# A change to a kernel

A Trainium2 kernel in raw Bass. Each change is traced through the code before it is run; then its result is given, and at the end why.

## The inputs

From the reference program:

~~~python
D_MODEL = 1024
BATCH = 1
SEQ = 256
DEPTH = 2
GRID_W = 64
CTX_LEN = 256
Q_BLOCK = 128
ROPE_BASE = 10000.0
EPS = 1e-6
MLA_HEADS = 8
MLA_NOPE = 64
MLA_ROPE = 32
MLA_QK = MLA_NOPE + MLA_ROPE
MLA_V = 64
MLA_Q_RANK = 384
MLA_KV_RANK = 256
GQA_HEADS = 8
GQA_KV_HEADS = 2
GQA_GROUP = GQA_HEADS // GQA_KV_HEADS
GQA_DIM = 64
FOUR_GROUPS = 4
FOUR_GROUP_DIM = 128
FOUR_WIDTH = FOUR_GROUPS * FOUR_GROUP_DIM
D_FF = 2816
CONV_W = 3
N_BRANCH = 3
KV_COLS = MLA_KV_RANK + MLA_ROPE + 2 * GQA_KV_HEADS * GQA_DIM
Q_COLS = MLA_Q_RANK + GQA_HEADS * GQA_DIM
FOUR_START = KV_COLS + Q_COLS
GATE_START = FOUR_START + FOUR_WIDTH
IN_COLS = GATE_START + N_BRANCH * D_MODEL
A_HEADS = 8
A_HEAD_DIM = 64
A_WIDTH = A_HEADS * A_HEAD_DIM
DILATED_PATTERNS = ((128, 1), (512, 4), (2048, 16))
A_HALF_STEPS = 64
A_BLOCK = 64
REL_BUCKETS = 32
REL_MAX_DISTANCE = 1024
B_HEADS = 4
B_KEY_DIM = 128
B_VAL_DIM = 256
B_K_WIDTH = B_HEADS * B_KEY_DIM
B_V_WIDTH = B_HEADS * B_VAL_DIM
CHUNK = 32
def setup_inputs(seed=0):
    out = dict(first_inputs(seed))
    for name, value in second_inputs(seed + 1).items():
        if name != "x":
            out[name + "_2"] = value
    return out
def setup_inputs(seed=0):
    import zlib
    import numpy as np
    out = dict(_drawn_inputs(seed))
    spreads = {}
    factors = {'ctx': 2.968,
     'b_mod': 3.808,
     'g_norm1': 8.0,
     'g_norm2': 6.056,
     'g_cq': 8.0,
     'g_ckv': 8.0,
     'g_qn_mla': 8.0,
     'g_kn_mla': 8.0,
     'g_qn_gqa': 8.0,
     'g_kn_gqa': 8.0,
     'conv_b': 8.0,
     'gla_gate_up_2': 2.674,
     'gla_gate_bias_2': 7.741,
     'gla_norm_2': 28.764,
     'hgrn_lower_bounds_2': 8.0,
     'hgrn_norm_2': 25.542,
     'rel_bias_2': 8.0}
    for name, (base, spread) in spreads.items():
        noise = np.random.default_rng([zlib.crc32(name.encode()), seed]).standard_normal(out[name].shape)
        drawn = base * np.exp(spread * noise) if base else spread * noise
        out[name] = __import__('jax').numpy.asarray(drawn.astype(out[name].dtype))
    for name, factor in factors.items():
        out[name] = (out[name] * factor).astype(out[name].dtype)
    return out
~~~

## The kernel

This version passes the check below. Parts that the changes do not touch are left out, as marked.

~~~python
from contextlib import ExitStack
import concourse.bass as bass
import numpy as np
from concourse import mybir
F32 = mybir.dt.float32
F32R = mybir.dt.float32r
U32 = mybir.dt.uint32
ALU = mybir.AluOpType
ACT = mybir.ActivationFunctionType
AX = mybir.AxisListType
P = 128
D = 1024
KD = D // P
SEQ = 256
DEPTH = 2
EPS = 1e-6
LN_EPS = 1e-5
HEADS = 8
# ... lines 19 to 26 left out
D_FF = 2816
KF = D_FF // P
MOD = 6 * D
MOD_TILES = MOD // P
# ... lines 31 to 34 left out
B_HEADS, B_KEY, B_VAL = 4, 128, 256
GATE_RANK = 16
MIX = A_WIDTH + B_HEADS * B_VAL
KM = MIX // P
AT_QA, AT_KA, AT_VA, AT_QB, AT_KB, AT_VB = 0, 512, 1024, 1536, 2048, 2560
AT_LR, AT_GATE_AB = 3584, 3616
C_HEADS, C_DIM = 12, 128
# ... lines 42 to 44 left out
CHUNK = 32
CHUNKS = SEQ // CHUNK
DEEPNORM_ALPHA = (2 * DEPTH) ** 0.25
DIFFS = 2 * SEQ - 1
BUCKETS = 32
MASKED = -1e30
RING = 2
PAIRS = 2
MERGE_ROWS = 18
SLOT = MERGE_ROWS * P
COLS = 256
CHUNK8 = KD * COLS
# ... lines 57 to 71 stand in the diff
        self.turn, self.made, self.reads = 0, 0, [0] * GEMM_BANKS
        self.loop = None
# ... lines 74 to 86 left out
    def enter(self, i, banks, events):
        per = [0] * GEMM_BANKS
        for j in range(banks):
            per[(self.turn + j) % GEMM_BANKS] += 1
        self.loop = (i, events, per, self.made, list(self.reads))
    def leave(self, times):
        _, events, per, made, reads = self.loop
        assert self.made - made == events and [a - b for a, b in zip(self.reads, reads)] == per
        self.made = made + times * events
        self.reads = [r + times * p for r, p in zip(reads, per)]
        self.loop = None
class Tally:
    def __init__(self, sem):
        self.sem, self.n, self.loop = sem, 0, None
    def next(self, by=1):
        self.n += by
        return self.now()
# ... lines 104 to 106 left out
    def enter(self, i, per):
        self.loop = (i, per, self.n)
    def leave(self, times):
        _, per, n = self.loop
        assert self.n - n == per, (self.n - n, per)
        self.n, self.loop = n + times * per, None
# ... lines 113 to 115 left out
    def next(self, loads=1):
        s = self.n % RING
        self.n += 1
        return s, self.landed[s].next(16 * loads)
    def enter(self, i, loads):
        per = [0] * RING
        for j, k in enumerate(loads):
            per[(self.n + j) % RING] += 16 * k
        [t.enter(i, p) for t, p in zip(self.landed, per)]
        self.body = len(loads)
    def leave(self, times):
        [t.leave(times) for t in self.landed]
        self.n += self.body * (times - 1)
# ... lines 129 to 136 left out
def two_block_kernel(nc, a, out):
    ctx = ExitStack()
    with ctx:
        def sb(name, shape, dt=F32):
            return ctx.enter_context(nc.sbuf_tensor(name, shape, dt))
        def sem(name):
            return ctx.enter_context(nc.semaphore(name))
        pb = [ctx.enter_context(nc.psum_tensor(f"bank{i}", [P, 512], F32)) for i in range(8)]
        x_tok = sb("x_tok", [P, 4, D])
        ident = sb("ident", [P, P])
# ... lines 147 to 153 stand in the diff
        mod_gain = sb("mod_gain", [P, DEPTH, 2, KD, 2])
        eps = sb("eps", [P, 4])
        small = sb("small", [P, 96])
        lbv = sb("lbv", [P, 3, C_HEADS])
        SIZES = (RING * SLOT, 2 * PAIRS * SLOT, 2 * KD * 512, 24448)
        RAW, SPLIT, ACTS, X = (sum(SIZES[:i]) for i in range(4))
# ... lines 160 to 168 left out
        def rows(n, at, words):
            start, region = [r for r in regions if r[0] <= at][-1]
            return region[0:n, at - start:at - start + words]
        def view(at, *shape):
            return shaped(rows(P, at, int(np.prod(shape))), shape)
# ... lines 174 to 179 left out
        raw_w = view(RAW, RING, SLOT)
        w_co, w_fi = parts("weights", SPLIT, PAIRS, SLOT)
        hT = parts("normed", ACTS, KD, 512)
# ... lines 183 to 189 stand in the diff
        rel_sb = rows(BUCKETS, X + 20608, HEADS)
        lncount_sb = rows(HEADS, X + 20624, DIFFS)
# ... lines 192 to 218 left out
        mT_parts = parts("ffn_mid", X, KF, SEQ)
        m_sum = view(X + 14336, 2, SEQ)
# ... lines 221 to 223 left out
        sgT = view(ACTS + 4096, KM, SEQ)
# ... lines 225 to 236 left out
        qbT, kbT = view(X + 17920, 4, SEQ), view(X + 18944, 4, SEQ)
        vb = view(X + 19968, 2, D)
# ... lines 239 to 245 stand in the diff
        s_sb = view(X + 13312, 2, SEQ)
        pr2, prT2 = view(X + 13824, 2, SEQ), view(X + 14336, 2, SEQ)
# ... lines 248 to 251 left out
        gate_dram = nc.dram_tensor("gate_rows", [2 * DEPTH, 2 * KD, P], F32, kind="Internal").ap()
        diff_dram = nc.dram_tensor("bias_by_distance", [HEADS, DIFFS], F32, kind="Internal").ap()
        first_loaded = sem("first_loaded")
        x_loaded, loaded = sem("x_loaded"), sem("loaded")
        landed = [sem(f"weights_landed{i}") for i in range(RING)]
        coarse_ready, fine_ready = sem("coarse_ready"), sem("fine_ready")
        gemm_done = sem("gemm_done")
# ... lines 259 to 264 stand in the diff
        h_coarse, h_ready, act_coarse = sem("h_coarse"), sem("h_ready"), sem("act_coarse")
        ukv_loaded, uq_loaded, dft_loaded = sem("ukv_loaded"), sem("uq_loaded"), sem("dft_loaded")
        raw_ready, sq_ready, ssh_ready = sem("raw_ready"), sem("sq_ready"), sem("ssh_ready")
        rsh_ready, nrm_ready = sem("rsh_ready"), sem("nrm_ready")
        scores_done, max_done, exp_done = sem("scores_done"), sem("max_done"), sem("exp_done")
        pT_done, pT_copied, biased = sem("pT_done"), sem("pT_copied"), sem("biased")
        conv_mid, silu_done, m_done = sem("conv_mid"), sem("silu_done"), sem("m_done")
        bias_loaded, up_cleared, up_loaded = sem("bias_loaded"), sem("up_cleared"), sem("up_loaded")
        tri_loaded, ln_loaded, ln_root = sem("tri_loaded"), sem("ln_loaded"), sem("ln_root")
        abs_ready, lng_ready, gate_ready = sem("abs_ready"), sem("lng_ready"), sem("gate_ready")
        d_ready, exps_ready = sem("d_ready"), sem("exps_ready")
        qe_ready, kd_ready, qd_ready = sem("qe_ready"), sem("kd_ready"), sem("qd_ready")
        scan_read, o_sq, y_ready = sem("scan_read"), sem("o_sq"), sem("y_ready")
        f_ready, lb_ready, lb_diff = sem("f_ready"), sem("lb_ready"), sem("lb_diff")
        out_saved = sem("out_saved")
# ... lines 280 to 287 left out
        def _(pe):
# ... lines 289 to 306 left out
            def begin():
                b = u.bank()
                if u.loop is not None or u.reads[b] > 1:
                    pe.wait_ge(bank_read[b], u.reads_now(b, 1))
                return pb[b]
            def end(mm):
                mm.then_inc(gemm_done, 1)
                u.event()
            def evacuated(reads=None):
                for b in range(GEMM_BANKS):
                    if u.reads[b]:
                        pe.wait_ge(bank_read[b], u.reads_now(b) if reads is None else reads[b])
            def seen_next(s, by=1):
                pe.wait_ge(s, seen[s].next(by))
            def enter_loop(i, units, events, loads, split):
                u.enter(i, units, events)
                ring.enter(i, loads)
                fine.enter(i, len(loads) if split else 0)
# ... lines 325 to 332 left out
            def transposes(ins, parts_in=P, width=P):
                ps = begin()
                for j, blk in enumerate(ins):
                    w = blk.shape[1]
                    mm = nc.tensor.transpose(ps[0:w, j * width:j * width + parts_in], blk, ident[0:parts_in, 0:parts_in])
                end(mm)
# ... lines 339 to 363 left out
            def mod_product():
                w = weights()[:, 0:CHUNK8].rearrange("p (k n) -> p k n", k=KD)
                ps = begin()
                for k in range(KD):
                    mm = nc.tensor.matmul(ps[0:2, 0:COLS], sil_c[:, k, :], w[:, k, :], start=(k == 0), stop=(k == KD - 1))
                end(mm)
                release()
# ... lines 371 to 379 left out
            def norm(nt):
                for t in range(nt):
                    seen_next(xn_ready)
                    for half in range(2):
                        transposes([xn[:, t % 2, k * P:(k + 1) * P] for k in range(4 * half, 4 * half + 4)])
                pe.wait_ge(h_ready, seen[h_ready].next(nt))
# ... lines 386 to 446 left out
            def heads_loop(heads, score, value, p_sb, pT_sb, kt0, nkt, scores_read, fill, fills):
                base = seen[scores_read].n
                seen[scores_read].next(heads)
                for i in range(heads + 3):
# ... lines 451 to 465 left out
                    if i >= 3:
                        J = seen[pT_copied].next()
# ... lines 468 to 552 left out
            def ffn_down(l):
# ... lines 554 to 556 left out
                with pe.Fori(0, D // COLS) as i:
                    enter_loop(i, nt, 3 + nt, [1] * 4, split)
                    k0 = 0
                    for part, rows in enumerate(DOWN_ROWS):
# ... lines 561 to 577 left out
                        if not split:
                            release()
                        k0 += rows
# ... lines 581 to 599 stand in the diff
                norm(4)
                project(l)
# ... lines 602 to 609 left out
                mix_out(l)
# ... lines 611 to 619 stand in the diff
            def features():
                w = split_weights(KD, COLS)
                for j in range(2):
                    feature_product(w, KD, j * P, xT, SEQ)
# ... lines 624 to 675 left out
            def mixer_out(ys):
                pe.wait_ge(y_ready, seen[y_ready].next(ys))
                for _ in range(D // COLS):
                    for part in range(2):
# ... lines 680 to 682 left out
                        for t in range(2):
                            mm = token_rows(accs[t][:, 0:COLS], y2T, OUT_ROWS * part, t, w, OUT_ROWS, COLS, part == 0, part == 1)
                            if part == 1:
# ... lines 686 to 698 stand in the diff
            for t in range(2):
                heads_loop(HEADS,
                           lambda h: (qaT[(h % 2) * 64:(h % 2) * 64 + 64, h // 2, t * P:(t + 1) * P],
                                      kaT[(h % 2) * 64:(h % 2) * 64 + 64, h // 2, :]),
                           lambda h, kt: va[:, kt, h * 64:h * 64 + 64], pr2, prT2, 0, 2, biased,
# ... lines 704 to 714 stand in the diff
                v = vb[:, :, grp * 512:(grp + 1) * 512]
                for d in range(2):
                    scored = scan_scores(d)
                    chained = scan_states(d, B_VAL, v, scored)
                    if grp == 0:
                        features()
# ... lines 721 to 727 stand in the diff
            features()
# ... lines 729 to 744 left out
        def _(act):
            u = Units()
            ring = Ring(landed)
            coarse = Tally(coarse_ready)
            done = Tally(act_done)
# ... lines 750 to 778 stand in the diff
                b = u.bank()
                act.wait_ge(gemm_done, u.event())
                return b, pb[b]
            def skip(n=1):
                for _ in range(n):
                    u.bank()
                    u.event()
            def read(ins, b):
                ins.then_inc(bank_read[b], 1)
            def step(ins):
                ins.then_inc(act_done, 1)
                done.next()
            def settle():
                act.wait_ge(act_done, done.now())
            def evacuated():
                for b in range(GEMM_BANKS):
                    if u.reads[b]:
                        act.wait_ge(bank_read[b], u.reads_now(b))
            def seen_next(s, by=1):
                act.wait_ge(s, seen[s].next(by))
            def copy_out(dst, m=P, n=512):
                b, ps = take()
                read(nc.scalar.copy(dst, ps[0:m, 0:n]), b)
            def split(size, loads=1):
# ... lines 803 to 808 left out
            def coarse_of(dst):
                b, ps = take()
                n = dst.shape[1] * dst.shape[2]
                nc.scalar.copy(dst, ps[:, 0:n].rearrange("p (k t) -> p k t", k=dst.shape[1])).then_inc(act_coarse, 1)
            mod_chunks = [0]
            def mod_chunk(last=False):
                if mod_chunks[0]:
                    skip()
                if not last:
# ... lines 818 to 829 stand in the diff
                    if t >= 2:
                        act.wait_ge(h_ready, before + t - 1)
                    b, ps = take()
                    for k in range(4):
                        m = nc.scalar.activation(affine[:, t % 2, k, :], ps[:, k * P:(k + 1) * P], ACT.Identity,
                                                 scale=mod_gain[:, l, second, k, t // 2:t // 2 + 1],
                                                 bias=mod_t[:, l, 3 * KD * second + k, t // 2:t // 2 + 1])
# ... lines 837 to 932 left out
            def heads_loop(heads, p_sb, pT_sb, nk, s_in, fill, fills):
                made = []
                for i in range(heads + 2):
                    if i < heads:
                        J = sent[exp_done].next()
# ... lines 938 to 943 left out
                    if i >= 2:
                        J = sent[pT_copied].next()
# ... lines 946 to 1017 left out
            def ffn_down(l):
                nt = items_of(l)
# ... lines 1020 to 1032 left out
                u.enter(0, nt, 3 + nt)
                [u.event() for _ in range(3)]
                skip(nt)
# ... lines 1036 to 1059 stand in the diff
                project(l)
                act.wait_ge(diff_saved, 16)
# ... lines 1062 to 1072 left out
                act.wait_ge(x_done, updates)
# ... lines 1074 to 1078 left out
            def turn_x():
                for t in range(2):
                    for half in range(2):
                        coarse_of(xT[0][:, 4 * half:4 * half + 4, t * P:(t + 1) * P])
            def features(func, dst, scale=1.0, following=CHUNK8):
                split(following)
                for j in range(2):
                    b, ps = take()
                    read(nc.scalar.activation(dst(j), ps[:, 0:SEQ], func, scale=scale), b)
# ... lines 1088 to 1132 left out
            def layer_norm():
                for t in range(2):
                    seen_next(ln_root)
                    nc.scalar.activation(small[:, 80 + t:81 + t], small[:, 73 + 2 * t:74 + 2 * t], ACT.Sqrt,
                                         bias=eps[:, 3:4]).then_inc(roots_ready, 1)
            turn_x()
            split(CHUNK8)
            copy_out(lrT, 2 * GATE_RANK, SEQ)
            for dst in (qaT, kaT):
                for c in range(2):
# ... lines 1143 to 1150 stand in the diff
                filled[0] += 1
                if c < 2:
                    features(ACT.Copy, lambda j: qbT[:, 2 * c + j, :], scale=B_KEY ** -0.5)
# ... lines 1154 to 1157 left out
                filled[0] += 1
                tokens(vb[:, :, c * COLS:(c + 1) * COLS])
# ... lines 1160 to 1176 stand in the diff
            seen[y_ready].next(2)
            for grp in range(2):
# ... lines 1179 to 1230 left out
        def _(dve):
# ... lines 1232 to 1238 left out
            def take():
                b = u.bank()
                dve.wait_ge(gemm_done, u.event())
                return b, pb[b]
            def skip(n=1):
                for _ in range(n):
                    u.bank()
                    u.event()
            def read(ins, b):
                ins.then_inc(bank_read[b], 1)
            def step(ins):
                ins.then_inc(dve_done, 1)
                done.next()
            def settle():
                dve.wait_ge(dve_done, done.now())
            def link(ins):
                step(ins)
                settle()
            def evacuated():
                for b in range(GEMM_BANKS):
                    if u.reads[b]:
                        dve.wait_ge(bank_read[b], u.reads_now(b))
            def seen_next(s, by=1):
                dve.wait_ge(s, seen[s].next(by))
            def copy_out(dst, m=P, n=512):
                b, ps = take()
                read(nc.vector.tensor_copy(dst, ps[0:m, 0:n]), b)
            def fine(size):
                s, p = slots[0] % RING, coarse.n % PAIRS
                slots[0] += 1
                dve.wait_ge(coarse_ready, coarse.next())
                nc.vector.tensor_tensor(w_fi[:, p, 0:size], raw_w[:, s, 0:size], w_co[:, p, 0:size].bitcast(F32),
                                        ALU.subtract).then_inc(fine_ready, 1)
# ... lines 1272 to 1277 left out
            def split_here(parts, src):
                link(nc.vector.tensor_copy(parts[0], src))
                return nc.vector.tensor_tensor(parts[1], src, parts[0].bitcast(F32), ALU.subtract)
            def later():
                b = u.bank()
                return b, u.event()
# ... lines 1284 to 1286 left out
            def mod_out(unit, l, c, n):
                b, ps = made(unit)
                at = slice(2 * c, 2 * (c + n))
                bias = cols[:, 5, l * MOD_TILES + 2 * c:l * MOD_TILES + 2 * (c + n)]
                bias = bias.rearrange("p (m s) -> p m s", s=1).to_broadcast([P, 2 * n, 2])
                read(nc.vector.tensor_tensor(mod_t[:, l, at, :], ps[:, 0:4 * n].rearrange("p (m s) -> p m s", s=2), bias, ALU.add), b)
# ... lines 1293 to 1297 left out
            def mod_chunk(units=None, last=False):
# ... lines 1299 to 1311 left out
            def norm(l, second, nt):
# ... lines 1313 to 1315 left out
                for t in range(nt):
                    if t >= 2:
# ... lines 1318 to 1323 stand in the diff
            def norm_out(l, t, second, used):
                skip()
                b, ps = take()
# ... lines 1327 to 1339 left out
                nc.vector.tensor_tensor(hT[1][:, :, at], affine[:, t % 2, :, :], hT[0][:, :, at].bitcast(F32),
                                        ALU.subtract).then_inc(h_ready, 1)
# ... lines 1342 to 1384 left out
            def heads_prep(l):
# ... lines 1386 to 1429 left out
                products = [later() for _ in range(2)]
                chunk = None
# ... lines 1432 to 1442 stand in the diff
                    skip(2)
                    if l == 0:
                        chunks.append(mod_units())
                    sums_of(0, kind)
                    finish(0, kind, t)
                    if chunks:
                        mod_chunk(chunks[0])
                        chunk = chunks[1]
# ... lines 1451 to 1460 left out
            def heads_loop(heads, nk, dst, bias, fill, fills):
                for i in range(heads + 3):
                    if i < heads:
                        n_max[0] += 1
                        J = n_max[0]
# ... lines 1466 to 1477 left out
                    if i >= 3:
                        b, ps = take()
                        J = n_max[0] - 3 if i < heads else n_max[0] - (heads + 2 - i)
# ... lines 1481 to 1535 left out
            def ffn_up(l):
# ... lines 1537 to 1550 left out
                def pair(f, last=False):
# ... lines 1552 to 1556 left out
                    for j in range(2):
                        b = taps(f + j + KF, conv_v, j)
                        dve.wait_ge(bank_read[b], u.reads_now(b))
                        seen_next(silu_done)
                        gated = (conv_s[:, j, 0:n], conv_v[:, j, 0:n])
# ... lines 1562 to 1575 stand in the diff
                    for p in range(2):
                        pair(i * 4 + 2 * p)
# ... lines 1578 to 1581 left out
            def ffn_down(l):
                nt = items_of(l)
                split = l == DEPTH - 1
                dve.wait_ge(gates_loaded, 16 * GATE_LOADS[2 * l + 1])
                with dve.Fori(0, D // COLS) as i:
# ... lines 1587 to 1596 left out
                    for c in (u, coarse):
                        c.leave(D // COLS)
                n_x[0] += (D // COLS - 1) * nt
                slots[0] += 4 * (D // COLS - 1) if split else 4 * (D // COLS)
# ... lines 1601 to 1617 stand in the diff
            dve.wait_ge(loaded, 16 * OTHER_LOADS)
# ... lines 1619 to 1625 stand in the diff
                if l == 0:
                    dve.wait_ge(diff_saved, 16)
# ... lines 1628 to 1640 left out
                dve.wait_ge(x_done, n_x[0])
# ... lines 1642 to 1650 left out
            def turn_x():
                for t in range(2):
                    for half in range(2):
                        fine_of(xT, 4 * half, 4, t * P, P)
            def chunk(following=CHUNK8, units=2):
                fine(following)
                skip(units)
# ... lines 1658 to 1720 left out
            def mixer_out(following):
                for c in range(D // COLS):
# ... lines 1723 to 1726 left out
                    elif following:
                        fine(following)
                    for t in range(2):
                        b, ps = take()
# ... lines 1731 to 1744 stand in the diff
                    link(nc.vector.tensor_scalar(xs, xs, small[:, 72 + 2 * t:73 + 2 * t], small[:, 82 + t:83 + t],
                                                 ALU.subtract, ALU.mult))
                    link(nc.vector.tensor_tensor(xs, xs, lnb[:, 0, :], ALU.mult))
# ... lines 1748 to 1755 stand in the diff
                b, ps = take()
                read(nc.vector.tensor_tensor(ya, ps[:, :].rearrange("p (k t) -> p k t", k=4), sgT[:, 0:4, t * P:(t + 1) * P],
# ... lines 1758 to 1776 stand in the diff
            for _ in range(2):
                chunk()
# ... lines 1779 to 1862 left out
        def _(pool):
            loads = [0]
            def load(dst, src):
                pool.dma_start(dst, src).then_inc(loaded, 16)
                loads[0] += 1
# ... lines 1868 to 1882 stand in the diff
            load(dft_d[:, :, :], a["c_dft_d"].rearrange("p (s n) -> p s n", s=2))
            load(rope_m[:, :, :, :], a["c_rope_m"].rearrange("(t p) (s n) -> p t s n", p=P, s=2))
# ... lines 1885 to 1889 left out
            updates = 0
            heads = 0
            for l in range(DEPTH):
                if l:
                    pool.wait_ge(x_done, updates)
# ... lines 1895 to 1903 left out
                if l == 0:
                    pool.wait_ge(mod_ready, 2)
                    pool.dma_start(gate_dram.rearrange("c r n -> r c n"),
                                   gate_rows.rearrange("r (c n) -> r c n", c=2 * DEPTH)).then_inc(gates_saved, 16)
                    pool.wait_ge(gates_saved, 16)
                def gates(use):
                    for s in range(items_of(l) // 2):
                        src = bass.AP(gate_dram.tensor, (2 * l + use) * 2 * D + s * P, [[0, P], [2 * P, KD], [1, P]])
                        pool.dma_start(gate_b[:, s, :].rearrange("p (k n) -> p k n", k=KD), src).then_inc(gates_loaded, 16)
                pool.wait_ge(y_ready, KD * (l + 1))
                gates(0)
# ... lines 1915 to 1920 stand in the diff
                src = bass.AP(diff_dram.tensor, t * P, [[1, P], [DIFFS, HEADS], [1, SEQ]])
                pool.wait_ge(diff_saved, 16)
                pool.dma_start(biasH[:, t, :, :], src).then_inc(bias_loaded, 16)
            pool.wait_ge(up_cleared, 1)
            for d in range(2):
                pool.dma_start(up_sb[d * GATE_RANK:(d + 1) * GATE_RANK, d, :], a["gla_gate_up_2"][0, d]).then_inc(up_loaded, 16)
# ... lines 1927 to 1932 left out
            def scan(d, q, k):
                run, _, last, _ = decay[d]
                pool.wait_ge(exps_ready, n_exps[0] + 2)
                nc.gpsimd.tensor_tensor(last, last, k, ALU.mult).then_inc(kd_ready, 1)
# ... lines 1937 to 1952 left out
        def _(sp):
            n = [0]
            kinds = {"mm": gemm_done, "fine": fine_ready}
            def load(pieces):
                if n[0] >= RING:
                    kind, v = slot_release[n[0] - RING]
                    sp.wait_ge(kinds[kind], v)
                fill(n[0] % RING, pieces)
                n[0] += 1
            def fill(s, pieces):
                at = 0
                for src in pieces:
                    k, w = src.shape[1], src.shape[2]
                    sp.dma_start(raw_w[:, s, at:at + k * w].rearrange("p (k n) -> p k n", k=k), src).then_inc(landed[s], 16)
                    at += k * w
            def stream(times, slots, pieces_of):
# ... lines 1969 to 1977 left out
                n[0] += slots * (times - 1)
            def chunks(w, start, end):
# ... lines 1980 to 1986 stand in the diff
                w_o, w_up, w_down = kview(a["w_o"][l]), kview(a["w_up"][l]), kview(a["w_down"][l])
                chunks(w_in, 0, AT_GATE)
# ... lines 1989 to 2030 left out
    norm = 1.0 / np.sqrt(SEQ * P)
# ... lines 2032 to 2041 left out
    half, exact = BUCKETS // 2, BUCKETS // 4
# ... lines 2043 to 2079 left out
~~~

## The check

Each version is built for the chip and then run in the instruction-level simulator with its race detector on. The run must end, and the outputs must be finite and agree with the reference within bounds. A version can fail by a data race, a semaphore race, a deadlock, NaN or inf, wrong values, a read of memory that it has not written, or a refusal by the build. The simulator fills memory that was never written with NaN and refuses most reads of bytes that still belong to an earlier tile. The race detector takes semaphore waits and drains, with what follows from them, as order. Queue order serves between TensorE's matmuls and transposes, except in the row-tile case below; on another engine it does not order a compute instruction's write after an earlier compute instruction's read, whatever the distance. It also counts as data races, when nothing orders them, two engines on one PSUM bank and 32-partition quadrant, reads included; two matmuls from different row tiles of one tiling mode into one bank and quadrant; and two Pool instructions in which different Q7 cores both read or both write the same 16 partitions, the cores being counted from each operand's start partition. A wait on an engine's compute instruction covers its earlier compute instructions. Most reads of SBUF or PSUM bytes last written under another tensor's name are refused, padding included.

## Change 1, to the kernel above

~~~diff
--- before.py
+++ after.py
@@ -57,15 +57,15 @@
 DOWN_ROWS = (6, 6, 5, 5)
 OUT_ROWS = 6
 GEMM_BANKS = 4
-SHEET_ROWS = [109, 88, 109, 88, 68, DEPTH * MOD_TILES]
+SHEET_ROWS = [109, 88, 109, 88, 52, DEPTH * MOD_TILES, 2 * KD]
 T_TAP0, T_TAP1, T_G1, T_G2, T_CKV, T_CQ = 0, 44, 88, 96, 104, 106
 T_TAP2, T_CONVB = 0, 44
-T_GATE_BIAS, T_GLA, T_HGRN, T_LB, T_C = 0, 8, 16, 28, 52
-FIRST_SHEETS, OTHER_SHEETS = (4, 5, 0, 1), (2, 3)
+T_GATE_BIAS, T_GLA, T_HGRN, T_LB = 0, 8, 16, 28
+C_SHEET = len(SHEET_ROWS) - 1
 FIRST_MOD = 2 * D // COLS
 MOD_CHUNKS = MOD // COLS
 MOD_FILLS = (1, 3, 6, 8, 11, 13)
-FIRST_LOADS, OTHER_LOADS = 16, 22
+FIRST_LOADS, OTHER_LOADS = 3, 35
 X_UPDATES = 48
 class Units:
     def __init__(self):
@@ -147,7 +147,7 @@
         dft_d = sb("dft_d", [P, 2, P])
         rope_m = sb("rope_m", [P, 2, 2, ROPE // 2])
         rope_g = sb("rope_g", [P, 2, 2, GQA_DIM // 2])
-        cols = sb("cols", [P, 6, P])
+        cols = sb("cols", [P, len(SHEET_ROWS), P])
         g_rows = sb("g_rows", [P, DEPTH, 320])
         sil_c = sb("sil_c", [P, KD, 2])
         mod_t = sb("mod_t", [P, DEPTH, MOD_TILES, 2])
@@ -183,7 +183,7 @@
         squares = view(X, 4 * D)
         xn = view(X + 8192, 2, D)
         affine = view(X + 10240, 2, KD, P)
-        sheets = view(X + 16000, 6, P)
+        sheets = view(X + 16000, len(SHEET_ROWS), P)
         first_rows = rows(2, X + 8192, 2 * D)
         mod_row = rows(2, X + 24192, COLS)
         onehot_sb = rows(BUCKETS, X + 20096, DIFFS)
@@ -239,7 +239,7 @@
         gate_ab = view(X + 22016, 2, 4, SEQ)
         lrT = rows(2 * GATE_RANK, X + 24064, SEQ)
         up_sb = shaped(rows(2 * GATE_RANK, X + 16384, 2 * 512), (2, 512))
-        zt = view(X + 6144, D)
+        zt = view(X + 1024, D)
         biasH = view(X + 6144, 2, HEADS, SEQ)
         qaT, kaT = view(X + 10240, 4, SEQ), view(X + 11264, 4, SEQ)
         va = view(X + 12288, 2, 512)
@@ -259,6 +259,7 @@
         bank_read = [sem(f"bank_read{i}") for i in range(GEMM_BANKS)]
         dve_done, act_done = sem("dve_done"), sem("act_done")
         silu_ready, diff_ready, diff_saved = sem("silu_ready"), sem("diff_ready"), sem("diff_saved")
+        mid_ready, mid_coarse = sem("mid_ready"), sem("mid_coarse")
         mod_ready, gates_saved, gates_loaded = sem("mod_ready"), sem("gates_saved"), sem("gates_loaded")
         x_done = sem("x_done")
         roots_ready, xn_ready = sem("roots_ready"), sem("xn_ready")
@@ -581,19 +582,15 @@
                     leave_loop(D // COLS)
             seen[m_done].next()
             pe.wait_ge(first_loaded, 16 * FIRST_LOADS)
-            for s in FIRST_SHEETS:
+            transposes([sheets[0:2 * KD, C_SHEET, :]], parts_in=2 * KD)
+            pe.wait_ge(silu_ready, 1)
+            for _ in range(FIRST_MOD):
+                mod_product()
+            pe.wait_ge(loaded, 16 * OTHER_LOADS)
+            for s in range(C_SHEET):
                 transposes([sheets[0:SHEET_ROWS[s], s, :]], parts_in=SHEET_ROWS[s])
-            pe.wait_ge(silu_ready, 1)
-            with pe.Fori(0, FIRST_MOD // RING) as i:
-                enter_loop(i, RING, RING, [1] * RING, False)
-                for _ in range(RING):
-                    mod_product()
-                leave_loop(FIRST_MOD // RING)
             evacuated()
             transposes([first_rows[:, m * P:(m + 1) * P] for m in range(2 * FIRST_MOD)], parts_in=2, width=2)
-            pe.wait_ge(loaded, 16 * OTHER_LOADS)
-            for s in OTHER_SHEETS:
-                transposes([sheets[0:SHEET_ROWS[s], s, :]], parts_in=SHEET_ROWS[s])
             ps = begin()
             end(nc.tensor.matmul(ps[0:HEADS, 0:DIFFS], rel_sb, onehot_sb, start=True, stop=True))
             for l in range(DEPTH):
@@ -611,9 +608,9 @@
                 norm(items_of(l))
                 ffn_up(l)
                 ffn_down(l)
-            def turn_x(updates):
-                pe.wait_ge(x_done, updates)
+            def turn_x(*updates):
                 for t in range(2):
+                    pe.wait_ge(x_done, updates[t])
                     for half in range(2):
                         transposes([x_tok[:, t, k * P:(k + 1) * P] for k in range(4 * half, 4 * half + 4)])
                 evacuated()
@@ -686,13 +683,18 @@
                                 end(mm)
                         if part == 0:
                             end(mm)
-            turn_x(X_UPDATES)
+            turn_x(X_UPDATES, X_UPDATES)
             w = split_weights(KD, P)
             feature_product(w, KD, 0, xT, SEQ)
             for _ in range(4):
                 features()
             for _ in range(2):
                 tokens()
+            pe.wait_ge(up_loaded, 32)
+            for d in range(2):
+                for h in range(B_HEADS):
+                    ps = begin()
+                    end(nc.tensor.matmul(ps[:, 0:SEQ], up_sb[:, d, h * P:(h + 1) * P], lrT, start=True, stop=True))
             for _ in range(2):
                 features()
             evacuated()
@@ -704,11 +706,6 @@
                            features if t == 0 else tokens, AB_FILLS)
                 evacuated()
                 transposes([oa[:, t, k * P:(k + 1) * P] for k in range(4)])
-            pe.wait_ge(up_loaded, 32)
-            for d in range(2):
-                for h in range(B_HEADS):
-                    ps = begin()
-                    end(nc.tensor.matmul(ps[:, 0:SEQ], up_sb[:, d, h * P:(h + 1) * P], lrT, start=True, stop=True))
             for _ in range(2):
                 features()
             for grp in range(2):
@@ -721,7 +718,7 @@
                     scan_out(d, B_VAL, v, pb[6:8], chained)
                 scan_norm(B_VAL)
             mixer_out(2 + 2)
-            turn_x(X_UPDATES + 2)
+            turn_x(X_UPDATES + 1, X_UPDATES + 2)
             for _ in range(3):
                 features()
             tokens()
@@ -750,29 +747,9 @@
             seen = {s: Tally(s) for s in (x_done, h_ready, raw_ready, ssh_ready, max_done, pT_done, m_done, lng_ready,
                                           f_ready, d_ready, scan_read, ln_root, y_ready, nrm_ready)}
             sent = {s: Tally(s) for s in (exp_done, pT_copied)}
-            loads = [0]
-            def load(dst, src):
-                act.dma_start(dst, src).then_inc(first_loaded, 16)
-                loads[0] += 1
-            def rows(sheet, at, ap, n):
-                load(sheets[at:at + n, sheet, :], ap.rearrange("(k p) -> k p", p=P))
-            rows(4, T_C, a["c"][0], KD)
-            rows(4, T_C + KD, a["c_ctx"], KD)
-            load(ident[:, :], a["c_ident"])
-            rows(4, T_GATE_BIAS, a["gla_gate_bias_2"].rearrange("e d n -> (e d n)"), 8)
-            rows(4, T_GLA, a["gla_norm_2"][0], 8)
-            rows(4, T_HGRN, a["hgrn_norm_2"][0], C_HEADS)
-            rows(4, T_LB, a["hgrn_lower_bounds_2"].rearrange("e n -> (e n)"), 2 * C_HEADS)
-            rows(5, 0, a["b_mod"].rearrange("l n -> (l n)"), DEPTH * MOD_TILES)
-            rows(1, T_TAP2, a["conv_w"][0, 2], 2 * KF)
-            rows(1, T_CONVB, a["conv_b"][0], 2 * KF)
-            rows(0, T_TAP0, a["conv_w"][0, 0], 2 * KF)
-            rows(0, T_TAP1, a["conv_w"][0, 1], 2 * KF)
-            rows(0, T_G1, a["g_norm1"][0], KD)
-            rows(0, T_G2, a["g_norm2"][0], KD)
-            rows(0, T_CKV, a["g_ckv"][0], 2)
-            rows(0, T_CQ, a["g_cq"][0], 3)
-            assert loads[0] == FIRST_LOADS, loads
+            act.dma_start(sheets[0:KD, C_SHEET, :], a["c"][0].rearrange("(k p) -> k p", p=P)).then_inc(first_loaded, 16)
+            act.dma_start(sheets[KD:2 * KD, C_SHEET, :], a["c_ctx"].rearrange("(k p) -> k p", p=P)).then_inc(first_loaded, 16)
+            act.dma_start(ident[:, :], a["c_ident"]).then_inc(first_loaded, 16)
             act.dma_start(x_tok[:, 0:2, :], a["x"][0].rearrange("(t p) d -> p t d", p=P)).then_inc(x_loaded, 16)
             act.dma_start(x_tok[:, 2:4, :], a["ctx"][0].rearrange("(t p) d -> p t d", p=P)).then_inc(x_loaded, 16)
             def take():
@@ -818,12 +795,17 @@
                     ring.next()
                     skip()
                     mod_chunks[0] += 1
-            def norm(l, second, nt):
+            def squares_of_x(nt):
                 for t in range(nt):
                     step(nc.scalar.activation(squares[:, t * D:(t + 1) * D], x_tok[:, t, :], ACT.Square, accum_out=small[:, t:t + 1]))
+            def norm(l, second, nt):
+                if l or second:
+                    squares_of_x(nt)
                 settle()
                 nc.scalar.activation(small[:, 4:4 + nt], small[:, 0:nt], ACT.Sqrt, scale=1.0 / D,
                                      bias=eps[:, 0:1]).then_inc(roots_ready, 1)
+                if not second:
+                    split(CHUNK8)
                 act.wait_ge(mod_ready, 1 if l == second == 0 else 2)
                 before = seen[h_ready].n
                 for t in range(nt):
@@ -1036,24 +1018,19 @@
                 u.leave(D // COLS)
                 [ring.next() for _ in range(4 * (D // COLS))]
             seen[m_done].next()
-            for s in FIRST_SHEETS:
+            copy_out(cols[:, C_SHEET, 0:2 * KD], n=2 * KD)
+            evacuated()
+            nc.scalar.activation(sil_c[:, :, :], cols[:, C_SHEET, 0:2 * KD].rearrange("p (s k) -> p k s", s=2),
+                                 ACT.Silu).then_inc(silu_ready, 1)
+            act.wait_ge(x_loaded, 32)
+            squares_of_x(4)
+            skip(FIRST_MOD)
+            [ring.next() for _ in range(FIRST_MOD)]
+            for s in range(C_SHEET):
                 copy_out(cols[:, s, 0:SHEET_ROWS[s]], n=SHEET_ROWS[s])
-                if s == 4:
-                    evacuated()
-                    nc.scalar.activation(sil_c[:, :, :], cols[:, 4, T_C:T_C + 2 * KD].rearrange("p (s k) -> p k s", s=2),
-                                         ACT.Silu).then_inc(silu_ready, 1)
-            u.enter(0, RING, RING)
-            skip(RING)
-            u.leave(FIRST_MOD // RING)
-            [ring.next() for _ in range(FIRST_MOD)]
-            skip()
-            for s in OTHER_SHEETS:
-                copy_out(cols[:, s, 0:SHEET_ROWS[s]], n=SHEET_ROWS[s])
-            skip()
-            act.wait_ge(x_loaded, 32)
+            skip(2)
             updates = 0
             for l in range(DEPTH):
-                split(CHUNK8)
                 if l:
                     act.wait_ge(x_done, updates)
                 norm(l, 0, 4)
@@ -1143,8 +1120,17 @@
                     features(ACT.Copy, lambda j: dst[:, 2 * c + j, :])
             for c in range(2):
                 tokens(va[:, :, c * COLS:(c + 1) * COLS])
-            for c in range(2):
-                features(ACT.Silu, lambda j: sgT[:, 2 * c + j, :])
+            skip(2 * B_HEADS)
+            for d in range(2):
+                features(ACT.Silu, lambda j: sgT[:, 2 * d + j, :])
+                if d:
+                    seen_next(lng_ready)
+                evacuated()
+                step(nc.scalar.activation(zt.rearrange("p (h t) -> p h t", h=B_HEADS), gate_ab[:, d, :, :], ACT.Abs))
+                settle()
+                step(nc.scalar.activation(zt, zt, ACT.Exp, scale=-1.0))
+                settle()
+                nc.scalar.activation(zt, zt, ACT.Ln, bias=1.0).then_inc(abs_ready, 1)
             filled = [0]
             def fill_qk():
                 c = filled[0]
@@ -1160,17 +1146,6 @@
             for t in range(2):
                 heads_loop(HEADS, pr2, prT2, SEQ, s_sb, fill_v if t else fill_qk, AB_FILLS)
                 skip()
-            skip(2 * B_HEADS)
-            evacuated()
-            for d in range(2):
-                ztv = zt.rearrange("p (h t) -> p h t", h=B_HEADS)
-                if d:
-                    seen_next(lng_ready)
-                step(nc.scalar.activation(ztv, gate_ab[:, d, :, :], ACT.Abs))
-                settle()
-                step(nc.scalar.activation(zt, zt, ACT.Exp, scale=-1.0))
-                settle()
-                nc.scalar.activation(zt, zt, ACT.Ln, bias=1.0).then_inc(abs_ready, 1)
             for c in range(2, 4):
                 features(ACT.Silu, lambda j: sgT[:, 2 * c + j, :])
             exponentials(0, 1.0 / 16.0)
@@ -1318,6 +1293,8 @@
                         dve.wait_ge(gemm_done, used[t - 2])
                     nc.vector.tensor_scalar(xn[:, t % 2, :], x_tok[:, t, :], small[:, 8 + t:9 + t], None,
                                             ALU.mult).then_inc(xn_ready, 1)
+                    if t == 0 and not second:
+                        fine(CHUNK8)
                     if t >= 1:
                         norm_out(l, t - 1, second, used)
                 norm_out(l, nt - 1, second, used)
@@ -1432,11 +1409,11 @@
                 for s, (kind, t) in enumerate(tiles):
                     if kind == "k":
                         raw_keys(t, products)
-                    if chunk:
-                        mod_chunk(chunk)
                     if s:
                         finish(1, *tiles[s - 1])
                         skip(-(-GQA_HEADS_OF[tiles[s - 1][0]] // 4))
+                    if chunk:
+                        mod_chunk(chunk)
                     chunks = [mod_units()] if l == 0 else []
                     if s + 1 < len(tiles):
                         products = [later() for _ in range(2)]
@@ -1562,14 +1539,13 @@
                         if l < DEPTH - 1:
                             nc.vector.tensor_tensor(mT[:, bass.ds(f + j, 1), 0:n], *gated, ALU.mult).then_inc(m_done, 1)
                         else:
-                            link(nc.vector.tensor_tensor(m_sum[:, j, :], *gated, ALU.mult))
-                            split_here([v[:, bass.ds(f + j, 1), :] for v in mT_parts],
-                                       m_sum[:, j:j + 1, :]).then_inc(m_done, 1)
+                            dve.wait_ge(m_done, f + j + (KF * l - 1))
+                            nc.vector.tensor_tensor(m_sum[:, j, :], *gated, ALU.mult).then_inc(mid_ready, 1)
                 times = D_FF // COLS // 2
                 with dve.Fori(0, times) as i:
                     counts = (u, done, coarse, seen[conv_mid], seen[silu_done])
                     u.enter(i, 8, 8)
-                    done.enter(i, 8 if l < DEPTH - 1 else 16)
+                    done.enter(i, 8)
                     coarse.enter(i, 4)
                     seen[conv_mid].enter(i, 8)
                     seen[silu_done].enter(i, 4)
@@ -1601,17 +1577,16 @@
             for j, e in enumerate((EPS, MLA_QK * EPS, GQA_DIM * EPS, LN_EPS)):
                 step(nc.vector.memset(eps[:, j:j + 1], e))
             nc.vector.memset(small[:, 95:96], 0.0).then_inc(m_done, 1)
-            skip(len(FIRST_SHEETS))
-            with dve.Fori(0, FIRST_MOD // RING) as i:
-                u.enter(i, RING, RING)
-                for j in range(RING):
-                    copy_out(first_rows[:, bass.ds(i * (RING * COLS) + j * COLS, COLS)], 2, COLS)
-                u.leave(FIRST_MOD // RING)
+            skip()
+            for c in range(FIRST_MOD):
+                slots[0] += 1
+                copy_out(first_rows[:, c * COLS:(c + 1) * COLS], 2, COLS)
+            skip(C_SHEET)
+            rows_turned = later()
             evacuated()
-            mod_out(later(), 0, 0, FIRST_MOD)
+            mod_out(rows_turned, 0, 0, FIRST_MOD)
             evacuated()
             gains(0, 0).then_inc(mod_ready, 1)
-            skip(len(OTHER_SHEETS))
             b, ps = take()
             read(nc.vector.tensor_copy(diff_sb, ps[0:HEADS, 0:DIFFS]), b)
             dve.wait_ge(bank_read[b], u.reads_now(b))
@@ -1619,7 +1594,6 @@
             nc.vector.tensor_tensor(diff_sb, diff_sb, lncount_sb, ALU.add).then_inc(diff_ready, 1)
             dve.wait_ge(x_loaded, 32)
             for l in range(DEPTH):
-                fine(CHUNK8)
                 norm(l, 0, 4)
                 project(l)
                 latents(l)
@@ -1731,14 +1705,16 @@
                         xs = x_tok[:, t, c * COLS:(c + 1) * COLS]
                         read(nc.vector.scalar_tensor_tensor(out=xs, in0=xs, scalar=DEEPNORM_ALPHA, in1=ps[:, 0:COLS],
                                                             op0=ALU.mult, op1=ALU.add), b)
+                    if c % 2 == 1:
+                        evacuated()
+                        for t in range(2):
+                            at, half = 16 + 12 * t + 6 * (c // 2), slice((c - 1) * COLS, (c + 1) * COLS)
+                            step(nc.vector.bn_stats(small[:, at:at + 6], x_tok[:, t, half]))
             def layer_norm(l):
-                evacuated()
+                settle()
                 dve.wait_ge(ln_loaded, 32 * (l + 1))
                 for t in range(2):
-                    for half in range(2):
-                        step(nc.vector.bn_stats(small[:, 16 + 6 * half:22 + 6 * half], x_tok[:, t, half * 512:(half + 1) * 512]))
-                    settle()
-                    nc.vector.bn_aggr(small[:, 72 + 2 * t:74 + 2 * t], small[:, 16:28]).then_inc(ln_root, 1)
+                    nc.vector.bn_aggr(small[:, 72 + 2 * t:74 + 2 * t], small[:, 16 + 12 * t:28 + 12 * t]).then_inc(ln_root, 1)
                     seen_next(roots_ready)
                     link(nc.vector.reciprocal(small[:, 82 + t:83 + t], small[:, 80 + t:81 + t]))
                     xs = x_tok[:, t, :]
@@ -1748,8 +1724,19 @@
                     nc.vector.tensor_tensor(xs, xs, lnb[:, 1, :], ALU.add).then_inc(x_done, 1)
             turn_x()
             chunk(units=1)
-            for _ in range(8):
+            for _ in range(6):
                 chunk()
+            for d in range(2):
+                for h in range(B_HEADS):
+                    b, ps = take()
+                    at = T_GATE_BIAS + d * B_HEADS + h
+                    read(nc.vector.tensor_scalar(gate_ab[:, d, h, :], ps[:, 0:SEQ], cols[:, 4, at:at + 1], None, ALU.add), b)
+            for d in range(2):
+                chunk()
+                seen_next(abs_ready)
+                z = gate_ab[:, d, :, :]
+                nc.vector.scalar_tensor_tensor(out=z, in0=z, scalar=0.0, in1=zt.rearrange("p (h t) -> p h t", h=B_HEADS),
+                                               op0=ALU.min, op1=ALU.subtract).then_inc(lng_ready, 1)
             dve.wait_ge(bias_loaded, 32)
             for t in range(2):
                 heads_loop(HEADS, SEQ, oa[:, t, :], lambda h: biasH[:, t, h, ::-1], chunk, AB_FILLS)
@@ -1758,19 +1745,7 @@
                                              ALU.mult), b)
                 dve.wait_ge(bank_read[b], u.reads_now(b))
                 split_here([v[:, 0:4, t * P:(t + 1) * P] for v in y2T], ya).then_inc(y_ready, 1)
-            for d in range(2):
-                for h in range(B_HEADS):
-                    b, ps = take()
-                    at = T_GATE_BIAS + d * B_HEADS + h
-                    read(nc.vector.tensor_scalar(gate_ab[:, d, h, :], ps[:, 0:SEQ], cols[:, 4, at:at + 1], None, ALU.add), b)
             step(nc.vector.memset(sTm[:, :, :, :], 0.0))
-            evacuated()
-            for d in range(2):
-                seen_next(abs_ready)
-                z = gate_ab[:, d, :, :]
-                m = nc.vector.scalar_tensor_tensor(out=z, in0=z, scalar=0.0, in1=zt.rearrange("p (h t) -> p h t", h=B_HEADS),
-                                                   op0=ALU.min, op1=ALU.subtract)
-                m.then_inc(lng_ready, 1)
             dve.wait_ge(lng_ready, 2)
             dve.wait_ge(tri_loaded, 16)
             settle()
@@ -1868,15 +1843,19 @@
             def rows(sheet, at, ap, n):
                 load(sheets[at:at + n, sheet, :], ap.rearrange("(k p) -> k p", p=P))
             for l in range(DEPTH):
-                if l:
-                    rows(2 * l, T_TAP0, a["conv_w"][l, 0], 2 * KF)
-                    rows(2 * l, T_TAP1, a["conv_w"][l, 1], 2 * KF)
-                    rows(2 * l, T_G1, a["g_norm1"][l], KD)
-                    rows(2 * l, T_G2, a["g_norm2"][l], KD)
-                    rows(2 * l, T_CKV, a["g_ckv"][l], 2)
-                    rows(2 * l, T_CQ, a["g_cq"][l], 3)
-                    rows(2 * l + 1, T_TAP2, a["conv_w"][l, 2], 2 * KF)
-                    rows(2 * l + 1, T_CONVB, a["conv_b"][l], 2 * KF)
+                rows(2 * l, T_TAP0, a["conv_w"][l, 0], 2 * KF)
+                rows(2 * l, T_TAP1, a["conv_w"][l, 1], 2 * KF)
+                rows(2 * l, T_G1, a["g_norm1"][l], KD)
+                rows(2 * l, T_G2, a["g_norm2"][l], KD)
+                rows(2 * l, T_CKV, a["g_ckv"][l], 2)
+                rows(2 * l, T_CQ, a["g_cq"][l], 3)
+                rows(2 * l + 1, T_TAP2, a["conv_w"][l, 2], 2 * KF)
+                rows(2 * l + 1, T_CONVB, a["conv_b"][l], 2 * KF)
+            rows(4, T_GATE_BIAS, a["gla_gate_bias_2"].rearrange("e d n -> (e d n)"), 8)
+            rows(4, T_GLA, a["gla_norm_2"][0], 8)
+            rows(4, T_HGRN, a["hgrn_norm_2"][0], C_HEADS)
+            rows(4, T_LB, a["hgrn_lower_bounds_2"].rearrange("e n -> (e n)"), 2 * C_HEADS)
+            rows(5, 0, a["b_mod"].rearrange("l n -> (l n)"), DEPTH * MOD_TILES)
             load(onehot_sb, a["c_onehot"])
             load(rel_sb, a["rel_bias_2"])
             load(lncount_sb, a["c_lncount"])
@@ -1915,6 +1894,15 @@
                 updates += 4 * items_of(l)
                 pool.wait_ge(x_done, updates)
                 gates(1)
+                if l == DEPTH - 1:
+                    with pool.Fori(0, KF // 2) as i:
+                        for j in range(2):
+                            m = m_sum[:, j:j + 1, :]
+                            co, fi = [v[:, bass.ds(i * 2 + j, 1), :] for v in mT_parts]
+                            pool.wait_ge(mid_ready, i * 2 + (j + 1))
+                            nc.gpsimd.tensor_copy(co, m).then_inc(mid_coarse, 1)
+                            pool.wait_ge(mid_coarse, i * 2 + (j + 1))
+                            nc.gpsimd.tensor_tensor(fi, m, co.bitcast(F32), ALU.subtract).then_inc(m_done, 1)
                 updates += 4 * items_of(l)
             pool.wait_ge(x_done, updates)
             for t in range(2):
@@ -1980,7 +1968,7 @@
                 for c in range(start, end, COLS):
                     load([w[:, :, c:min(c + COLS, end)]])
             w_mod = [kview(a["w_mod"][l]) for l in range(DEPTH)]
-            stream(FIRST_MOD // RING, RING, lambda i, j: [w_mod[0][:, :, bass.ds(i * (RING * COLS) + j * COLS, COLS)]])
+            chunks(w_mod[0], 0, FIRST_MOD * COLS)
             for l in range(DEPTH):
                 w_in = kview(a["w_in"][l])
                 w_br = [kview(a[w][l]) for w in ("w_br_mla", "w_br_gqa", "w_four")]
~~~

### Trace

1. Inventory, in diff order.
- Constants: sheet 6 (`C_SHEET`) for c and c_ctx, sheet 4 cut to 52 rows, load totals 3 and 35.
- `cols` and `sheets` grow to 7 sheets; `zt` moves from X+6144 to X+1024.
- New semaphores `mid_ready`, `mid_coarse`.
- PE: startup order, unrolled mod products, `turn_x` waits per t, the eight gate matmuls before the last two `features()`.
- ACT: three startup loads, early squares, `split` inside `norm`, gate Abs/Exp/Ln before the heads.
- DVE: `fine` inside `norm`, `mod_chunk` after `finish`, `m_sum` handed to Pool, startup order, `bn_stats` inside `mixer_out`, gate additions earlier.
- Pool: all other sheet loads, and a loop that splits `m_sum` into `mT_parts`. SP: eight mod chunks in plain form.

2. Load counts. Per layer there are 8 `rows` calls, so 16. Sheets 4 and 5 add 5, making 21. The old total was 22 with 8 rows for l=1, so 14 other loads exist. 16 + 5 + 14 = 35, which is the new constant. ACT issues 3. `sheets` ends at X+16000+896 = X+16896, below `onehot_sb` at X+20096. Both counts agree.

3. Startup units. PE makes 1 (c sheet), 8 (mod products), 6 (sheets), 1 (`first_rows`), 1 (bias by distance), total 17. ACT: one `copy_out`, `skip(8)`, 6 copies, `skip(2)`, 17. DVE: `skip()`, 8 copies, `skip(6)`, `later()`, `take()`, 17. `sil_c` reads `cols[:, C_SHEET]` after `evacuated()`. PE transposes `first_rows` after `evacuated()`. `mod_out` reads `cols[:, 5]` after DVE's `evacuated()`, which includes ACT's six copies. Closed.

4. Does early `squares_of_x(4)` touch live bytes? It writes X..X+4096; `first_rows` is X+8192..10240 and the sheets start at X+16000. `x_loaded` is waited at 32 first, and `settle()` precedes the Sqrt. Closed. In `norm`, ACT raises `roots_ready` before `split(CHUNK8)`, and DVE's `fine` comes after the first `xn_ready`, so neither waits in a circle.

5. Gate matmuls moved ahead of `evacuated()`: is `lrT` written when PE reads it? The `lrT` unit is followed by 8 feature units and the token units, so its bank among the four was used again. `begin()` waits `u.reads_now(b, 1)`, which includes that copy. Units on ACT are `skip(2 * B_HEADS)` after tokens; on DVE, `chunk(units=1)`, six chunks, then eight `take()`s. Both match PE.

6. Gate activations. ACT reads `gate_ab` after `evacuated()`, which covers DVE's eight additions. DVE reads it in the min/subtract only after `abs_ready`, so its own writes are also ordered through ACT. For d=1 ACT waits `lng_ready` at 1 before overwriting `zt`. Weight splits: DVE has done fine(7) before the additions, which is what PE needs for the first silu feature; fine(8) waits ACT's split inside `features`, issued before ACT waits for the additions. No cycle. Who else holds X+1024 at that time is partly in left-out lines; the printed lines put `mT_parts` there, finished before block two through `x_done`.

7. `bn_stats` columns are 16..27 for t=0 and 28..39 for t=1, after `evacuated()` over both quarters; `layer_norm` settles before `bn_aggr`. `turn_x(X_UPDATES + 1, X_UPDATES + 2)` follows one `x_done` per token tile. Closed on printed lines.

8. Now `m_sum`, two slots j=0,1 of 256 words. Product q = f+j goes into slot q % 2, since f is even. DVE: `dve.wait_ge(m_done, f + j + (KF * l - 1))`, then the multiply with `mid_ready` +1. Pool, per q: wait `mid_ready` ≥ q+1, `tensor_copy(co, m)`, wait `mid_coarse` ≥ q+1, `tensor_tensor(fi, m, co)` with `m_done` +1. Pool reads the slot in both instructions, so slot q % 2 is free only once Pool's subtraction for q-2 has completed. Pool's own read of `co` is ordered by `mid_coarse`.

9. Values of `m_done`. The startup memset adds 1: `nc.vector.memset(small[:, 95:96], 0.0).then_inc(m_done, 1)`. Layer 0 adds one per product, KF = 2816/128 = 22, so layer 1 starts at 23. After Pool finishes products 0..n-1 it is 23+n. Overwriting slot q % 2 needs q-1 products finished, thus 22+q. The wait asks q + 22 - 1 = 21+q.
- q=0: asks 21; nothing to protect.
- q=1: asks 22; nothing to protect.
- q=2: asks 23, already reached before Pool does anything; it needs 24 to know product 0 has been read.
- q=10 (middle): asks 31, eight products finished, 0..7; product 8 sits in the same slot and may still be being read.
- q=21 (last): asks 42, products 0..18; product 19 in slot 1 is unprotected.

10. Is the missing order supplied otherwise? Printed DVE waits around the multiply are `bank_read[b]`, `silu_done` and the taps' waits; these rise from ACT, DVE and PE. PE takes nothing from Pool while making up products; the mid values are consumed in `ffn_down`. `done.enter(i, 8)` agrees with the two removed links per product. Some lines of `pair` and `taps` are left out, but none is in the diff, and `mid_coarse` is new, so none can wait on it. The former `link` between multiply and split went away with this block. So DVE's write of product q and Pool's reads of product q-2 have no order between them. Both are SBUF accesses to the same 256 words in every partition.

11. Other parts of the Pool loop: the SBUF operands are legal for GpSimd; `mT_parts` writes follow `mid_ready`, and PE reads after `m_done`. The count ends at 45 = 1+44, matching PE's expectation. The loop ends, so a deadlock is not indicated.

12. Forecast: startup and gate moves close on the printed lines. The two-slot `m_sum` handoff is one count short on every product from q=2 on, so the race detector is expected to report DVE's write against Pool's read. Wrong values would only follow from that overlap and rank behind it.

Verdict before the run: it fails with a data race (chance of passing: 5 in 100).

### Result

The version deadlocked.

~~~text
DeadlockException: Deadlock detected!
simulate(): machine quiescent with 5 timeline(s) still parked — deadlock:
  Core 0: DVE waits for ACT, ACT waits for DVE.
  The program has branches, so an instruction said to be still to come may never run.
  Core 0: DVE is stuck at I-13275 (EventSemaphore, just before kernel.py:1267): bank_read3 (Sem111) is 3 and must be >= 4. ACT I-10710 (Activation, kernel.py:816) would add 1, but comes 10 instructions after I-10698, where ACT is stuck; 191 more instructions would add to it.
  Core 0: ACT is stuck at I-10698 (EventSemaphore, just before kernel.py:816): mod_ready (Sem119) is 0 and must be >= 1. DVE I-13281 (TensorScalarPtr, kernel.py:1285) would add 1, but comes 4 instructions after I-13275, where DVE is stuck; 1 more instruction would add to it.
  Core 0: SP is stuck at I-17318 (DMACopy, kernel.py:1954): fine_ready (Sem106) is 0 and must be >= 1. DVE I-13293 (TensorTensor, kernel.py:1245) would add 1, but comes 11 instructions after I-13275, where DVE is stuck; 114 more instructions would add to it.
  Core 0: PL is stuck at I-17152 (DMACopy, kernel.py:1876): diff_ready (Sem115) is 0 and must be >= 1. DVE I-13286 (TensorTensor, kernel.py:1594) would add 1, but comes 7 instructions after I-13275, where DVE is stuck.
  Core 0: PE is stuck at I-185 (EventSemaphore, just before kernel.py:338): xn_ready (Sem124) is 0 and must be >= 1. DVE I-13291 (TensorScalarPtr, kernel.py:1294) would add 1, but comes 10 instructions after I-13275, where DVE is stuck; 21 more instructions would add to it.
~~~

## Trying a fix

DVE stands at the waits before the `tensor_tensor` of `mod_out`, wanting `bank_read3` at 4 while it is 3. Seventeen startup units turn over four banks. Bank 3 gets units 3, 7, 11 and 15, counted from 0, and unit 15 is the `first_rows` transposes. The change runs `rows_turned = later()` before `evacuated()`, so DVE waits for the read of unit 15, which only its own `mod_out` makes. ACT's next increment there lies behind `mod_ready`, which DVE raises after `mod_out`; SP, Pool and PE wait on DVE. Step 3 called this closed. `evacuated()` has to come first: it then asks 3 of bank 3 and still covers ACT's six sheet copies. Another count is also one short, as steps 8 and 9 found: `m_done` starts at 1, so product q needs q + 22 before it reuses its `m_sum` slot.

~~~diff
--- before.py
+++ after.py
@@ -1540,5 +1540,5 @@
                             nc.vector.tensor_tensor(mT[:, bass.ds(f + j, 1), 0:n], *gated, ALU.mult).then_inc(m_done, 1)
                         else:
-                            dve.wait_ge(m_done, f + j + (KF * l - 1))
+                            dve.wait_ge(m_done, f + j + KF * l)
                             nc.vector.tensor_tensor(m_sum[:, j, :], *gated, ALU.mult).then_inc(mid_ready, 1)
                 times = D_FF // COLS // 2
@@ -1583,7 +1583,6 @@
                 copy_out(first_rows[:, c * COLS:(c + 1) * COLS], 2, COLS)
             skip(C_SHEET)
-            rows_turned = later()
             evacuated()
-            mod_out(rows_turned, 0, 0, FIRST_MOD)
+            mod_out(later(), 0, 0, FIRST_MOD)
             evacuated()
             gains(0, 0).then_inc(mod_ready, 1)
~~~

DVE's wait then counts only units 0 to 14, all read by ACT or by DVE before it, so `mod_out` runs and `mod_ready` rises. The unit order stays the same on all engines. The larger `m_done` wait asks only for Pool's product q-2, which needs nothing later from DVE. The main risk is a fault hidden until now, such as another user of X+1024 in left-out lines, or an order lost when the links around `m_sum` went. Chance of passing: 66 in 100.

The patched version passed the check.

The run confirms that the startup deadlock is gone and that no other fault shows in the simulator; the patched version was not run on a chip. Moving `later()` cures the fault and gives up nothing of the change. The `m_done` hunk was not tested alone. The cause's "product q needs q + 22" holds for a direct wait only, and the hunk was likely not needed: ACT's `m_done` waits, which would stand in left-out lines, may already cover the slot.

## Why change 1 failed

The deciding rule comes from the code: a wait may not count an increment that its own engine makes later. `u.bank()` counts the coming read and `evacuated()` asks for all counted reads. Before the change `evacuated()` stood ahead of `mod_out(later(), 0, 0, FIRST_MOD)`, so the reservation came after the wait. A chip would hang too (not run), since the semaphore wait cannot be satisfied.

The trace in hindsight. Step 3 counted 17 units on each engine and named ACT's six copies among the reads that the wait counts, but did not ask whether the read of the `later()` unit was counted too. PE's `begin()` tests `u.reads[b] > 1` straight after `u.bank()`, which shows that the call counts the read. The old order also stood in the diff. Step 11's remark that a deadlock was not indicated looked only at Pool's loop. Step 12 repeated the error of step 3 in saying that the startup moves close, and its forecast of a data race rested on step 10.

Steps 8 and 9 have the direct `m_done` arithmetic right: 21+q is asked where a direct wait would need 22+q. Step 10 was too sure that nothing else orders the pair. DVE also runs `seen_next(silu_done)` for each product, and ACT's `seen` holds `m_done`. An ACT wait on `m_done` before it refills `conv_s`, likely in left-out lines, would carry Pool's finish to DVE. Step 10 did not test this chain. The first run stopped before this code, and the patched version has the larger wait, so neither printed run shows a race there.

To carry over. When a unit's reservation moves across a wait for all counted reads, recount that bank's reads at the wait, and check that none is made by the waiting engine further down, or by another engine only after something that the waiting engine does further down. Before calling a short direct wait a race, follow the waits of the engines whose semaphores the writer also takes.
